# A change to a kernel

A Trainium2 kernel in raw Bass. Each change is traced through the code before it is run; then its result is given, and at the end why.

## The inputs

From the reference program:

~~~python
D_MODEL = 1024
BATCH = 1
SEQ = 256
DEPTH = 2
N_A_LAYERS = DEPTH // 2
N_B_LAYERS = DEPTH - N_A_LAYERS
N_DENSE_LAYERS = (DEPTH + 1) // 2
N_MOE_LAYERS = DEPTH // 2
A_HEADS = 8
A_HEAD_DIM = D_MODEL // A_HEADS
A_WIDTH = A_HEADS * A_HEAD_DIM
A_CHUNK = 32
B_HEADS = 16
B_KV_HEADS = 4
B_GROUP = B_HEADS // B_KV_HEADS
B_HEAD_DIM = D_MODEL // B_HEADS
CMP_BLOCK = 32
CMP_STRIDE = 16
CMP_HIDDEN = 256
SEL_BLOCK = 32
N_SELECT = 8
WINDOW = 512
Q_BLOCK = 64
N_BRANCH = 3
D_FF = 2816
N_EXPERTS = 8
TOP_K = 2
D_FF_EXPERT = 3584
NORM_EPS = 1e-6
SEL_BIG = 1e9
TINY = 1e-30
kernel_name = "yoco_hgrn2_nsa_moe_trunk"
_drawn_inputs = setup_inputs
def setup_inputs(seed: int = 0) -> dict:
    key = jax.random.key(seed)
    ks = jax.random.split(key, 25)
    dh = B_HEAD_DIM
    kv_cols = 6 * B_KV_HEADS * dh
    nsa_cols = B_HEADS * dh + N_BRANCH * B_HEADS
    return {
        "x": _normal(ks[0], (BATCH, SEQ, D_MODEL), 1.0),
        "norm_mix": 1.0 + _normal(ks[1], (DEPTH, D_MODEL), 0.02),
        "norm_ffn": 1.0 + _normal(ks[2], (DEPTH, D_MODEL), 0.02),
        "hgrn_w_in": _normal(ks[3], (N_A_LAYERS, D_MODEL, 4 * A_WIDTH), D_MODEL ** -0.5),
        "hgrn_w_out": _normal(ks[4], (N_A_LAYERS, A_WIDTH, D_MODEL), A_WIDTH ** -0.5),
        "hgrn_g_norm": 1.0 + _normal(ks[5], (N_A_LAYERS, A_HEAD_DIM), 0.02),
        "hgrn_lb_logits": _normal(ks[6], (N_A_LAYERS, A_WIDTH), 0.5),
        "kv_norm": 1.0 + _normal(ks[7], (D_MODEL,), 0.02),
        "kv_w": _normal(ks[8], (D_MODEL, kv_cols), D_MODEL ** -0.5),
        "cmp_pos_k": _normal(ks[9], (CMP_BLOCK, dh), 0.1),
        "cmp_w1_k": _normal(ks[10], (CMP_BLOCK * dh, CMP_HIDDEN), (CMP_BLOCK * dh) ** -0.5),
        "cmp_w2_k": _normal(ks[11], (CMP_HIDDEN, dh), CMP_HIDDEN ** -0.5),
        "cmp_pos_v": _normal(ks[12], (CMP_BLOCK, dh), 0.1),
        "cmp_w1_v": _normal(ks[13], (CMP_BLOCK * dh, CMP_HIDDEN), (CMP_BLOCK * dh) ** -0.5),
        "cmp_w2_v": _normal(ks[14], (CMP_HIDDEN, dh), CMP_HIDDEN ** -0.5),
        "k_norm": 1.0 + _normal(ks[15], (N_BRANCH, dh), 0.02),
        "nsa_w_in": _normal(ks[16], (N_B_LAYERS, D_MODEL, nsa_cols), D_MODEL ** -0.5),
        "nsa_w_out": _normal(ks[17], (N_B_LAYERS, B_HEADS * dh, D_MODEL), (B_HEADS * dh) ** -0.5),
        "nsa_q_norm": 1.0 + _normal(ks[18], (N_B_LAYERS, dh), 0.02),
        "ffn_w_gu": _normal(ks[19], (N_DENSE_LAYERS, D_MODEL, 2 * D_FF), D_MODEL ** -0.5),
        "ffn_w_down": _normal(ks[20], (N_DENSE_LAYERS, D_FF, D_MODEL), D_FF ** -0.5),
        "moe_router": _normal(ks[21], (N_MOE_LAYERS, D_MODEL, N_EXPERTS), D_MODEL ** -0.5),
        "moe_w_gu": _normal(ks[22], (N_MOE_LAYERS, N_EXPERTS, D_MODEL, 2 * D_FF_EXPERT), D_MODEL ** -0.5),
        "moe_w_down": _normal(ks[23], (N_MOE_LAYERS, N_EXPERTS, D_FF_EXPERT, D_MODEL), D_FF_EXPERT ** -0.5),
    }
def setup_inputs(seed=0):
    import zlib
    import numpy as np
    out = dict(_drawn_inputs(seed))
    spreads = {}
    factors = {'hgrn_g_norm': 3.165,
     'kv_norm': 5.166,
     'cmp_pos_k': 5.886,
     'k_norm': 4.073,
     'nsa_q_norm': 8.0,
     'cmp_pos_v': 7.895}
    for name, (base, spread) in spreads.items():
        noise = np.random.default_rng([zlib.crc32(name.encode()), seed]).standard_normal(out[name].shape)
        drawn = base * np.exp(spread * noise) if base else spread * noise
        out[name] = __import__('jax').numpy.asarray(drawn.astype(out[name].dtype))
    for name, factor in factors.items():
        out[name] = (out[name] * factor).astype(out[name].dtype)
    return out
~~~

## The kernel

This version passes the check below. Parts that the changes do not touch are left out, as marked.

~~~python
from contextlib import ExitStack
import concourse.bass as bass
import numpy as np
from concourse import mybir
F32 = mybir.dt.float32
F32R = mybir.dt.float32r
BF16 = mybir.dt.bfloat16
U8 = mybir.dt.uint8
I32 = mybir.dt.int32
ALU = mybir.AluOpType
ACT = mybir.ActivationFunctionType
AX = mybir.AxisListType
P = 128
T, D = 256, 1024
TB, KD = T // P, D // P
NH_A, DH_A = 8, 128
NH, NG, GRP, DH = 16, 4, 4, 64
DA = DH + 2
FF, FFE, NE = 2816, 3584, 8
CB, CS, NCMP, CH = 32, 16, 15, 256
EPS, TINY, NEG = 1e-6, 1e-30, -1e30
SLOTS = 7
ARENA = 16384
ITEM = 4096
N_HGRN_IN, N_HGRN_OUT, N_GU, N_DOWN, N_KV, N_CMP, N_Q, N_OUT = 8, 2, 11, 6, 3, 2, 2, 2
I_HOUT = N_HGRN_IN
I_GU = I_HOUT + N_HGRN_OUT
I_DOWN = I_GU + N_GU
I_KV = I_DOWN + N_DOWN
I_CMP = I_KV + N_KV
I_Q = I_CMP + N_CMP
I_OUT = I_Q + N_Q
I_MOE = I_OUT + N_OUT
HALF, RAWS, PARTS = ITEM // 2, 7, 3
NCH = FFE // 512
PER_E = 3 * NCH
# ... lines 37 to 42 stand in the diff
QT_BANK = ((4, 5), (2, 3), (4, 5), (4, 5))
UNITS = 12
OUT_BANK = (0, 1, 4, 5)
DOWN_BANK = (6, 7, 2, 3)
ROWS = 2 * P
# ... lines 48 to 59 left out
G_MIX0, G_MIX1, G_FFN0, G_FFN1, G_KV, G_HG = 0, 8, 16, 24, 32, 40
# ... lines 61 to 70 left out
    for tb in range(TB):
# ... lines 72 to 101 left out
def trunk(nc, x, norm_mix, norm_ffn, hgrn_w_in, hgrn_w_out, hgrn_g_norm, kv_norm, kv_w,
# ... lines 103 to 105 left out
    with ExitStack() as ctx:
# ... lines 107 to 111 left out
        ring = sb("ring", [P, SLOTS, ITEM])
# ... lines 113 to 116 left out
        xT = sb("xT", [P, KD, T])
# ... lines 118 to 121 left out
        gain = sb("gain", [P, 48])
        gnar = sb("gnar", [P, 4])
        small = sb("small", [P, 512])
        at_arena = -(-nc.sbuf_base // 32) * 32
        arena = sb("arena", [P, ARENA])
        bank = ctx.enter_context(nc.psum_tensor("bank", [P, 8, 512], F32))
# ... lines 128 to 140 left out
        def over(name, shape, at):
            return nc.alloc_sbuf_tensor_at(name, shape, F32R, offset=at)
        raw = ring[:, 1:5, :].rearrange("p s n -> p (s n)")[:, 0:RAWS * HALF].rearrange("p (s n) -> p s n", s=RAWS)
        w_hi = [over(f"w_hi{n}", [P, HALF], at0 + 4 * (ITEM + (RAWS + n) * HALF)) for n in range(PARTS)]
        w_lo = [over(f"w_lo{n}", [P, HALF], at0 + 4 * (ITEM * 6 + n * HALF if n < 2 else 0)) for n in range(PARTS)]
        x_hi, x_lo = (over(f"x_{n}", [P, KD, P], at_xT + 4 * i * KD * P) for i, n in enumerate(("hi", "lo")))
        t_hi, t_lo = (over(f"t_{n}", [P, 2, 4, P], at_arena + 4 * (ARENA - 2048 + 1024 * i)) for i, n in enumerate(("hi", "lo")))
        ring_lo = [over(f"ring_lo{n}", [P, ITEM], at0 + 4 * n * ITEM) for n in range(SLOTS)]
        f_xhi, f_xlo = over("f_xhi", [P, KD, T], at_xs), over("f_xlo", [P, KD, T], at_xT)
# ... lines 150 to 155 stand in the diff
        a_x, a_ql, a_kl = A(NH_A, T), A(NH_A, T), A(NH_A, T)
        a_st = A(2, TB, 4, P)
        a_v = A(TB, D)
        a_so = xT[:, 0:4, :].rearrange("p k t -> p (k t)").rearrange("p (g j t) -> p g j t", g=2, j=4)
        a_sg = xs
        a_oT = arena[:, 4 * 2048:5 * 2048].rearrange("p (k t) -> p k t", k=KD)
        a_on = arena[:, 3 * 2048:4 * 2048].rearrange("p (b n) -> p b n", b=TB)
        a_sq = arena[:, 5 * 2048:6 * 2048].rearrange("p (b n) -> p b n", b=4)
        A = Area(2 * N_GU * T)
        f_sl = A(4, 256)
        f_hm = A(2, TB, 256)
        A = Area()
        b_xk = A(KD, T)
# ... lines 169 to 176 left out
        U = A.at
# ... lines 178 to 181 left out
        b_w2 = A(2, 2, DH)
        b_pos = A(P)
# ... lines 184 to 187 left out
        b_wg = A(KD, 48)
        b_p = b_xk.rearrange("p k t -> p (k t)").rearrange("p (u n) -> p u n", u=2)
        A = Area(U + 2 * 8 * DA + 512)
# ... lines 191 to 193 left out
        A = Area()
# ... lines 195 to 211 left out
        b_zero = arena[:, U + 4096:U + 4096 + 512]
        x_rows = nc.dram_tensor("x_rows", [NE * ROWS, D], F32, kind="Internal").ap()
        y_rows = nc.dram_tensor("y_rows", [NE * ROWS, D], F32, kind="Internal").ap()
        slot_full = [sem(f"slot_full{s}") for s in range(SLOTS)]
        q_used, q_hi, q_lo, f_x_ok, f_h_ok = (sem(n) for n in ("q_used", "q_hi", "q_lo", "f_x_ok", "f_h_ok"))
        x_in, const_in, gain_in, misc_in, wr_in = (sem(n) for n in ("x_in", "const_in", "gain_in", "misc_in", "wr_in"))
# ... lines 218 to 220 left out
        xT_ps, xT_dve, xT_act = sem("xT_ps"), sem("xT_dve"), sem("xT_act")
# ... lines 222 to 227 left out
        sg_ready, res_ps = sem("sg_ready"), sem("res_ps")
# ... lines 229 to 231 left out
        kv_ps, kv_sq, kv_ss, kv_rs, kv_norm_ok, kv_raw = (
            sem(n) for n in ("kv_ps", "kv_sq", "kv_ss", "kv_rs", "kv_norm_ok", "kv_raw"))
# ... lines 234 to 238 left out
        q_ps, q_sq, q_ss, q_rs, qa_ready, qT_ps, qT_ready = (
            sem(n) for n in ("q_ps", "q_sq", "q_ss", "q_rs", "qa_ready", "qT_ps", "qT_ready"))
# ... lines 241 to 249 left out
        zero_made, x_zero, idx_ready, P_ready, x_put, x_full, x_ps, x_hi_ok, x_lo_ok = (
            sem(n) for n in ("zero_made", "x_zero", "idx_ready", "P_ready", "x_put", "x_full", "x_ps", "x_hi_ok", "x_lo_ok"))
# ... lines 252 to 259 left out
        S_SS, S_MS, S_RS = 0, 8, 16
# ... lines 261 to 267 left out
        S_NEG = 450
# ... lines 269 to 278 left out
        def inverse(i, tb):
            at = S_SS + 3 * (2 * i + tb) + 2
# ... lines 281 to 283 left out
        def halves(v, m):
            return v.rearrange("p n t -> p (n t)").rearrange("p (b w m) -> p b w m", w=2, m=m)
        def full(i):
            return 32 * (i // SLOTS + 1)
        def quarter_used(d):
            n, a = divmod(d, 4)
            if n < N_GU:
                return (gu_ps, 2 * n + 2) if a == 3 else (q_used, 3 * n + a + 1)
            return q_used, 3 * N_GU + d - 4 * N_GU + 1
# ... lines 293 to 298 stand in the diff
            if i < I_GU:
                return res_ps, (i - I_HOUT) + 3
            if i < I_DOWN:
                return gu_ps, 2 * (i - I_GU) + 2
            if i < I_KV - 1:
                return quarter_used(4 * (i - I_GU) + 3)
# ... lines 305 to 311 stand in the diff
                return q_ps, i - I_Q + 3
            return res_ps, 8 + (i - I_OUT) + 3
        def gu_item(c, half):
            return half if c == 0 else 3 * c - 1 + half
# ... lines 316 to 330 left out
        def _(sp):
            sp.dma_start(h[:, 0, :], x[0, 0:P, :]).then_inc(x_in, 16)
            sp.dma_start(h[:, 1, :], x[0, P:T, :]).then_inc(x_in, 16)
            i = 0
            def load(parts):
                nonlocal i
                if i >= SLOTS:
                    sp.wait_ge(*left(i - SLOTS))
                for dst, src in parts:
                    sp.dma_start(dst, src).then_inc(slot_full[i % SLOTS], 16)
# ... lines 341 to 360 left out
            for c in range(N_KV):
                load(columns(kv_w, c * 512))
            for a in range(N_CMP):
                dst = slot(i).rearrange("p (j c) -> p j c", j=16)
                load([(dst[DH * kv:DH * kv + DH, :, :],
                       w1[a * 16 * DH:(a + 1) * 16 * DH, :].rearrange("(j d) c -> d j c", d=DH))
# ... lines 367 to 372 stand in the diff
            def halves_of(e, E, first, last):
                for s in range(first, last):
                    (_, kind, c), a = expert_items[s // 2], s % 2
                    if not (isinstance(E, int) and HALVES * E + s < RAWS):
                        sp.wait_ge(lo_ready, E * HALVES + (s - RAWS + 1))
                    if kind == "down":
# ... lines 379 to 383 left out
                    dst = raw[:, s % RAWS, :].rearrange("p (k c) -> p k c", c=D if kind == "down" else 512)
                    sp.dma_start(dst, src).then_inc(raw_full[s % RAWS], 16)
            def all_experts(E0):
                halves_of(0, E0, 0, RAWS)
                with sp.Fori(0, NE - 1) as e:
# ... lines 389 to 401 stand in the diff
            with sp.If(most > P):
                all_experts(NE)
                sp.wait_ge(h_ready, 13)
            for j in range(4):
                half, tb = divmod(j, 2)
                sp.wait_ge(sc_taken, j + 1)
                sp.dma_start(out[0, P * tb:P * tb + P, 512 * half:512 * half + 512],
                             h[:, tb, 512 * half:512 * half + 512]).then_inc(out_done, 16)
            sp.wait_ge(out_done, 64)
        @block.gpsimd
        def _(pool):
# ... lines 413 to 438 left out
                inverse_rms(S_O + 12 * j, 4, DH_A, oss_ready, j + 1, ors_ready)
            norm(1)
            norm(2)
            for tb in range(TB):
# ... lines 443 to 448 stand in the diff
                           b_zero.unsqueeze(1).broadcast_to([P, 2, 512])).then_inc(y_out, 16)
            for j in range(4):
                inverse_rms(S_K + 12 * j, 4, DH, kv_ss, j + 1, kv_rs)
            for n in range(4):
                inverse_rms(S_Q + 24 * n, 8, DH, q_ss, n + 1, q_rs)
                if n == 0:
                    inverse_rms(S_C, 1, DH, kc_ss, 1, kc_rs)
# ... lines 456 to 458 left out
            def stored(e, E, q):
                pool.wait_ge(y_ready, E + (2 + q))
                pool.dma_start(rows(y_rows, e, q), m_y).then_inc(y_out, 16)
# ... lines 462 to 467 left out
            def all_experts(E0, q):
                if q:
                    pool.wait_ge(x_ps, 2 * E0)
                    pool.dma_start(m_xg, rows(x_rows, 0, q)).then_inc(x_full, 16)
                with pool.Fori(0, NE - 1) as e:
                    E = e + E0
                    pool.wait_ge(x_ps, E * 2 + 2)
                    pool.dma_start(m_xg, rows(x_rows, e + 1, q)).then_inc(x_full, 16)
# ... lines 476 to 479 left out
            pool.wait_ge(x_zero, 64)
# ... lines 481 to 498 left out
        def _(act):
# ... lines 500 to 542 left out
            for n in range(9):
# ... lines 544 to 557 left out
                if n < 8:
                    act.wait_ge(proj_ready, 9 + n)
                    it, tb = divmod(n % 4, 2)
# ... lines 561 to 568 left out
            def o_turned(j):
                tb, grp = divmod(j, 2)
                act.wait_ge(oT_ps, j + 1)
                act.activation(a_oT[:, 4 * grp:4 * grp + 4, P * tb:P * tb + P],
                               bank[:, 4 + j, :].rearrange("p (k t) -> p k t", k=4),
                               ACT.Copy, scale=gain[:, G_HG:G_HG + 1]).then_inc(oT_act, 1)
# ... lines 575 to 583 left out
            def round_to(n):
                for d in range(quarters[0], min(n, N_QUART)):
                    act.wait_ge(slot_full[(I_GU + d // 4) % SLOTS], full(I_GU + d // 4))
                    if d >= F_PARTS:
                        act.wait_ge(*quarter_used(d - F_PARTS))
                    act.activation(f_whi[d % F_PARTS][:, :], quarter(d)[0], ACT.Copy).then_inc(q_hi, 1)
# ... lines 590 to 592 left out
            for j in range(4):
                tb, k0 = j // 2, 4 * (j % 2)
                act.wait_ge(xT_ps, 5 + j)
# ... lines 596 to 598 left out
                last.then_inc(f_x_ok, 1)
                if j % 2:
                    squared(1, tb, 2 * tb + 2, junk)
            for n in range(N_GU + 1):
                round_to(min(4 * n + 6, 4 * N_GU + F_PARTS))
                if n < N_GU:
                    for j in (2 * n, 2 * n + 1):
# ... lines 606 to 609 left out
                        act.activation(f_sl[:, j % 4, :], bank[:, j % 4, 0:256], ACT.Silu,
                                       scale=inverse(1, j % 2)).then_inc(sl_ready, 1)
                if n:
                    act.wait_ge(hT_ps, n)
                    act.activation(f_hhi[:, 2 * n - 2:2 * n, :].rearrange("p b t -> p (b t)"), bank[:, 4 + (n - 1) % 2, :],
                                   ACT.Copy).then_inc(f_h_ok, 1)
            round_to(N_QUART)
            def shared_turned(j, g0, dst):
                tb, k0 = j // 2, 4 * (j % 2)
                act.wait_ge(xT_ps, 9 + j)
                for k in range(k0, k0 + 4):
# ... lines 621 to 639 stand in the diff
                    act.activation(b_raw[:, tb, 0:512].rearrange("p (g v d) -> p v g d", v=2, g=NG),
                                   bank[:, KV_BANK[j], :].rearrange("p (v g d) -> p v g d", v=2, g=NG),
                                   ACT.Copy, scale=inverse(2, tb)).then_inc(kv_raw, 1)
                else:
                    if j > 2:
                        act.wait_ge(kv_ss, j - 2)
                    step(act.activation(b_v[:, it - 1, tb, :], bank[:, KV_BANK[j], 256:512], ACT.Copy,
# ... lines 647 to 652 stand in the diff
            act.wait_ge(gate_ps, 2)
            for tb in range(TB):
                act.wait_ge(neg_ok, tb + 1)
                act.activation(b_gate[:, tb, :], bank[:, 6, 64 * tb:64 * tb + 48], ACT.Exp,
                               scale=small[:, S_NEG + tb:S_NEG + tb + 1]).then_inc(gate_exp, 1)
            def q_square(n):
                act.wait_ge(q_ps, n + 1)
# ... lines 660 to 663 left out
                act.activation(b_sq[:, :], bank[:, Q_BANK[n], :], ACT.Square, scale=inverse(2, n // 2)).then_inc(q_sq, 1)
# ... lines 665 to 678 left out
            def turned_copied(u):
# ... lines 680 to 682 left out
                act.activation(b_pT[:, u % 2, 4:8, :], bank[:, 5, :].rearrange("p (n t) -> p n t", n=4),
                               ACT.Copy).then_inc(pT_act, 1)
            def heads_copied(tb, g):
                act.wait_ge(heads_ps, NG * tb + g + 1)
                act.activation(xT[:, 2 * g:2 * g + 2, P * tb:P * tb + P],
                               heads_bank(g).rearrange("p (k t) -> p k t", k=2), ACT.Copy).then_inc(heads_ok, 1)
# ... lines 689 to 733 left out
            def gathered(half, G, b=7):
                act.wait_ge(x_ps, G * 2 + (half + 1))
                for k in range(4 * half, 4 * half + 4):
                    last = act.activation(x_hi[:, k, :], bank[:, b, P * (k % 4):P * (k % 4) + P], ACT.Copy,
                                          scale=gain[:, G_FFN1 + k:G_FFN1 + k + 1])
# ... lines 739 to 795 left out
        def _(dve):
# ... lines 797 to 841 left out
            for n in range(1, 9):
                m = LEVELS[n]
                for grp in range(2):
                    hs = slice(4 * grp, 4 * grp + 4)
                    c_, x_, q_, k_, ql, kl = (halves(v[:, hs, :], m) for v in (a_c, a_x, a_q, a_k, a_ql, a_kl))
# ... lines 847 to 850 left out
                for grp in range(2):
                    take_pairs(n - 1, grp)
                    hs = slice(4 * grp, 4 * grp + 4)
                    c_, x_, q_, k_, ql, kl = (halves(v[:, hs, :], m) for v in (a_c, a_x, a_q, a_k, a_ql, a_kl))
# ... lines 855 to 864 left out
            for j in range(4):
# ... lines 866 to 875 left out
                dve.tensor_tensor(d3, d3, small[:, st + 8:st + 12].unsqueeze(2).broadcast_to([P, 4, DH_A]),
                                  ALU.mult).then_inc(on_ready, 1)
            quarters = [0]
            def rest_to(n):
                for d in range(quarters[0], min(n, N_QUART)):
                    dve.wait_ge(q_hi, d + 1)
                    dve.tensor_tensor(quarter(d)[1], quarter(d)[0], f_whi[d % F_PARTS][:, :].bitcast(F32),
                                      ALU.subtract).then_inc(q_lo, 1)
                quarters[0] = n
            rest_to(F_PARTS)
            def residual(first, j):
                tb, half = divmod(j, 2)
                dve.wait_ge(res_ps, first + j + 1)
# ... lines 889 to 891 left out
            def inner_low(j):
                tb, k0 = j // 2, 4 * (j % 2)
                dve.wait_ge(f_x_ok, j + 1)
# ... lines 895 to 899 left out
                last.then_inc(xT_dve, 1)
# ... lines 901 to 908 left out
            for n in range(N_GU + 1):
                rest_to(min(4 * n + 6, 4 * N_GU + F_PARTS))
                if n < N_GU:
                    for tb in range(TB):
# ... lines 913 to 916 left out
                        dve.scalar_tensor_tensor(f_hm[:, n % 2, tb, :], bank[:, j % 4, 256:512], inverse(1, tb),
                                                 f_sl[:, j % 4, :], ALU.mult, ALU.mult).then_inc(hm_ready, 1)
                if n:
                    dve.wait_ge(f_h_ok, n)
                    dve.tensor_tensor(f_hlo[:, 2 * n - 2:2 * n, :].rearrange("p b t -> p (b t)"), bank[:, 4 + (n - 1) % 2, :],
                                      f_hhi[:, 2 * n - 2:2 * n, :].rearrange("p b t -> p (b t)").bitcast(F32),
                                      ALU.subtract).then_inc(hT_ready, 1)
            rest_to(N_QUART)
            def shared_turned(j, g0, dst):
                tb, k0 = j // 2, 4 * (j % 2)
                dve.wait_ge(xT_ps, 9 + j)
                for k in range(k0, k0 + 4):
# ... lines 929 to 942 stand in the diff
                                  AX.X, ALU.add).then_inc(ss, 1)
                dve.wait_ge(rs, j + 1)
                dve.scalar_tensor_tensor(dst[:, :, 0:DH], src.rearrange("p (n d) -> p n d", n=n), inverse(2, j % 2),
                                         small[:, st + 2 * n:st + 3 * n].unsqueeze(2).broadcast_to([P, n, DH]),
                                         ALU.mult, ALU.mult)
                dve.tensor_copy(dst[:, :, DH:DA], pos).then_inc(told, 1)
# ... lines 949 to 955 left out
            def key_turned(j):
                br, tb = divmod(j, 2)
                dve.wait_ge(kT_ps, j + 1)
                dve.tensor_scalar(b_kT[0:DA, br, :, P * tb:P * tb + P],
                                  bank[0:DA, KT_BANK[j], :].rearrange("p (g t) -> p g t", g=NG),
                                  gnar[0:DA, GK + 1 + br:GK + 2 + br], None, ALU.mult).then_inc(kT_ready, 1)
# ... lines 962 to 965 left out
            def query_normed(n):
                it, tb = n % 2, n // 2
# ... lines 968 to 974 left out
                dve.scalar_tensor_tensor(dst[:, :, 0:DH], bank[:, Q_BANK[n], :].rearrange("p (n d) -> p n d", n=8),
                                         inverse(2, tb), small[:, st + 16:st + 24].unsqueeze(2).broadcast_to([P, 8, DH]),
                                         ALU.mult, ALU.mult)
                dve.tensor_copy(dst[:, :, DH:DA], pos.rearrange("p (n w) -> p n w", w=2)).then_inc(qa_ready, 1)
            def query_turned(n):
                it, tb = n % 2, n // 2
                for a in range(2):
                    dve.wait_ge(qT_ps, 2 * n + a + 1)
                    hh = 8 * it + 4 * a
# ... lines 984 to 992 stand in the diff
                                bank[:, 2 + tb, :].rearrange("p (g t) -> p g t", g=NG)).then_inc(cT_ready, 1)
            dve.wait_ge(pos_ps, 1)
            dve.tensor_copy(b_posT, bank[:, 1, 0:CB]).then_inc(pos_ready, 1)
# ... lines 996 to 1001 stand in the diff
                    src = b_cT[:, g, CS * par:CS * par + 32 * k].rearrange("p (i j) -> p j i", j=32)
# ... lines 1003 to 1014 stand in the diff
                last = dve.tensor_copy(
                    b_hid[:, kv, :, :].rearrange("p n (g c) -> p n g c", g=NG)[:, :, :, 0:NCMP],
                    bank[:, 3, 256 * kv:256 * kv + 256].rearrange("p (n x) -> p n x", n=2)[:, :, 0:NG * NCMP]
# ... lines 1018 to 1028 left out
            dve.tensor_copy(b_kca[:, DH:DA], cf[:, C_CPOS:C_CPOS + 2]).then_inc(kca_ready, 1)
# ... lines 1030 to 1035 left out
            dve.tensor_scalar(b_kc[0:DA, :], bank[0:DA, 3, 0:P], gnar[0:DA, GK:GK + 1], None,
                              ALU.mult).then_inc(kcT_ready, 1)
# ... lines 1038 to 1043 left out
            def compressed_masked(tb):
# ... lines 1045 to 1047 left out
                dve.tensor_tensor(b_cp, bank[:, 5, :].rearrange("p (n c) -> p n c", n=NH),
                                  cf[:, C_CMASK + 32 * tb:C_CMASK + 32 * tb + 32].unsqueeze(1)
                                  .broadcast_to([P, NH, 32]), ALU.add).then_inc(cs_taken, 1)
                dve.wait_ge(cs_taken, tb + 1)
            def compressed_shifted(tb):
# ... lines 1053 to 1055 left out
                dve.tensor_tensor(b_cp, b_cp, small[:, st:st + 16].unsqueeze(2).broadcast_to([P, NH, 32]),
                                  ALU.subtract).then_inc(cs_shift, 1)
            def compressed_probs(tb):
# ... lines 1059 to 1066 left out
                dve.tensor_tensor(b_cp, b_cp, small[:, st + 16:st + 32].unsqueeze(2).broadcast_to([P, NH, 32]),
                                  ALU.mult).then_inc(cp_ready, 1)
# ... lines 1069 to 1101 left out
            def added(j):
                tb, half = divmod(j, 2)
# ... lines 1104 to 1301 left out
        def _(pe):
            mm, tp = nc.tensor.matmul, nc.tensor.transpose
# ... lines 1304 to 1316 left out
            def arrived(i):
                pe.wait_ge(slot_full[i % SLOTS], full(i))
            def cols(i):
                return slot(i).rearrange("p (k c) -> p k c", k=KD)
# ... lines 1321 to 1360 left out
            for n in range(9):
                if n < 8:
                    it, tb = divmod(n, 2)
# ... lines 1364 to 1423 left out
            def gu_quarter(n, a):
                wh, wl = parts(4 * n + a, 512)
                for kind, (x_, w) in enumerate(((f_xhi, wh), (f_xlo, wh), (f_xhi, wl))):
                    if kind == 2:
                        pe.wait_ge(q_lo, 4 * n + a + 1)
# ... lines 1429 to 1436 left out
            def down_quarter(f):
                wh, wl = parts(4 * N_GU + f, D)
# ... lines 1439 to 1441 left out
                for kind, tb, c in order:
                    if (kind, tb, c) == (2, 0, 0):
                        pe.wait_ge(q_lo, 4 * N_GU + f + 1)
                    x_, w = ((f_hhi, wh), (f_hlo, wh), (f_hhi, wl))[kind]
                    last = mm(bank[:, DOWN_BANK[2 * tb + c], :], x_[:, f, P * tb:P * tb + P], w[:, 0, 512 * c:512 * c + 512],
                              start=f == 0 and kind == 0, stop=f == 2 * N_GU - 1 and kind == 2)
                    if f == 2 * N_GU - 1 and kind == 2:
                        last.then_inc(res_ps, 1)
# ... lines 1450 to 1460 left out
            for n in range(N_GU):
                if n >= 2:
                    pe.wait_ge(hm_ready, 2 * n - 2)
                for a in range(4):
# ... lines 1465 to 1467 left out
                    if n == 0 and a == 2:
                        pe.wait_ge(xT_dve, 6)
# ... lines 1470 to 1474 left out
                    inner_turn(N_GU)
                if f % 2 == 0:
                    pe.wait_ge(hT_ready, f // 2 + 1)
                down_quarter(f)
# ... lines 1479 to 1491 stand in the diff
                for g in range(NG):
# ... lines 1493 to 1504 stand in the diff
                for g in range(NG):
                    last = tp(bank[:, 2 + tb, P * g:P * g + P], b_raw[:, tb, P * g:P * g + P], ident)
                last.then_inc(cT_ps, 1)
            tp(bank[:, 1, 0:CB], b_pos[0:CB, :], ident[0:CB, 0:CB]).then_inc(pos_ps, 1)
# ... lines 1509 to 1533 left out
            for kv in range(2):
                pe.wait_ge(hs_ready, kv + 1)
                for half in range(2):
                    n = 2 * kv + half
# ... lines 1538 to 1550 stand in the diff
                for a in range(2):
                    for hh in range(4):
                        last = tp(bank[0:DA, QT_BANK[n][a], P * hh:P * hh + P], b_aug[:, n % 2, 4 * a + hh, :], ident)
                    last.then_inc(qT_ps, 1)
# ... lines 1555 to 1622 left out
            def out_half(j, ks=range(KD)):
                tb, c = divmod(j, 2)
                arrived(I_OUT + c)
                for k in ks:
                    last = mm(bank[:, OUT_BANK[j], :], xT[:, k, P * tb:P * tb + P], cols(I_OUT + c)[:, k, :],
                              start=k == 0, stop=k == KD - 1)
                    if k == KD - 1:
                        last.then_inc(res_ps, 1)
# ... lines 1631 to 1633 left out
            for kv in range(2):
                for half in range(2):
                    last = mm(bank[:, 2, DH * kv:DH * kv + DH], b_hid[:, kv, half, :], b_w2[:, kv, half, :],
                              start=half == 0, stop=half == 1)
                last.then_inc(kvc_ps, 1)
            pe.wait_ge(kT_ready, 4)
            query(1)
            pe.wait_ge(kca_ready, 1)
# ... lines 1642 to 1662 stand in the diff
                if u + 2 < UNITS:
                    pe.wait_ge(p_ready, u + 1)
                    if u + 2 == 2 * NG:
                        pe.wait_ge(qT_ready, 8)
# ... lines 1667 to 1740 left out
            def product(dst, s, E, hi, lo, width, start, stop, told=None):
                pe.wait_ge(hi_ready, E * HALVES + (s + 1))
                wh, wl = part_of(s, w_hi), part_of(s, w_lo)
# ... lines 1744 to 1746 left out
                for k, n, b in order:
                    if (k, n, b) == (0, 2, 0):
                        pe.wait_ge(lo_ready, E * HALVES + (s + 1))
                    x_, w = ((hi, wh), (lo, wh), (hi, wl))[n]
# ... lines 1751 to 1757 left out
            def wide(c, up, E):
                for a in range(2):
                    if c == 0 and up == 0:
                        pe.wait_ge(x_lo_ok, E * 2 + (a + 1))
                    ks = range(4 * a, 4 * a + 4)
# ... lines 1763 to 1846 left out
        args.append(nc.dram_tensor(name, a.shape, mybir.dt.from_np(a.dtype), kind="ExternalInput").ap())
# ... lines 1848 to 1851 left out
~~~

## The check

Each version is built for the chip and then run in the instruction-level simulator with its race detector on. The run must end, and the outputs must be finite and agree with the reference within bounds. A version can fail by a data race, a semaphore race, a deadlock, NaN or inf, wrong values, a read of memory that it has not written, or a refusal by the build. The simulator fills memory that was never written with NaN and refuses most reads of bytes that still belong to an earlier tile.

## Change 1, to the kernel above

~~~diff
--- before.py
+++ after.py
@@ -37,6 +37,8 @@
 HALVES = 2 * PER_E
 QUART, F_PARTS = ITEM // 4, 3
 N_QUART = 4 * N_GU + FF // P
+N_PLACE = ((6, 0), (6, 2), (0, 0), (0, 2), (1, 0), (1, 2), (6, 0))
+N_PLACE_FREE = (2, 2, 4, 4, 6, 6, 4)
 KV_BANK = (4, 5, 6, 7, 0, 1)
 KT_BANK = (6, 7, 0, 1)
 Q_BANK = (0, 1, 6, 7)
@@ -150,6 +152,10 @@
         f_hlo, f_hhi = over("f_hlo", [P, 2 * N_GU, T], at_arena), over("f_hhi", [P, 2 * N_GU, T], at_arena + 4 * (2 * N_GU * T + 2048))
         f_whi = [over(f"f_whi{n}", [P, QUART], at_arena + 4 * (ARENA - (n + 1) * QUART)) for n in range(F_PARTS)]
         assert 4 * N_GU * T + 2048 + F_PARTS * QUART <= ARENA
+        n_arena = [over(f"n_arena{n}", [P, QUART], at_arena + 4 * at) for n, at in enumerate((2048, 9600, 10624))]
+        n_xhi, n_xlo = over("n_xhi", [P, KD, T], at_arena), over("n_xlo", [P, KD, T], at_arena + 4 * 6144)
+        q_xhi = ring_lo[6][:, 2 * QUART:4 * QUART].rearrange("p (k t) -> p k t", k=KD)
+        q_xlo = ring_lo[0][:, 0:2 * QUART].rearrange("p (k t) -> p k t", k=KD)
         ident = cf[:, C_ID:C_ID + P]
         A = Area()
         a_q, a_k, a_c = A(NH_A, T), A(NH_A, T), A(NH_A, T)
@@ -293,6 +299,23 @@
         def quarter(d):
             s, a = (I_GU + d // 4) % SLOTS, slice(QUART * (d % 4), QUART * (d % 4) + QUART)
             return ring[:, s, a], ring_lo[s][:, a]
+        def n_item(s):
+            return I_KV + s // 4 if s < 4 * N_KV else I_Q + s // 4 - N_KV
+        def n_quarter(s):
+            i, a = n_item(s) % SLOTS, slice(QUART * (s % 4), QUART * (s % 4) + QUART)
+            return ring[:, i, a], ring_lo[i][:, a]
+        def n_high(s):
+            if s < 6:
+                return (f_whi + n_arena)[s][:, :]
+            i, a = N_PLACE[s // 2 - 3]
+            a += s % 2
+            return ring_lo[i][:, QUART * a:QUART * a + QUART]
+        def n_free(s):
+            if s < 2:
+                return quarter_used(N_QUART - F_PARTS + s)
+            if s < 6:
+                return res_ps, 8
+            return kv_ps, N_PLACE_FREE[s // 2 - 3]
         def left(i):
             if i < I_HOUT:
                 return proj_ready, 2 * i + 2
@@ -305,7 +328,7 @@
             if i < I_KV:
                 return res_ps, 8
             if i < I_CMP:
-                return kv_ps, 2 * (i - I_KV) + 2
+                return q_ps, 4
             if i < I_Q:
                 return hid_ps, 2
             if i < I_OUT:
@@ -367,6 +390,12 @@
                       for kv, w1 in enumerate((cmp_w1_k, cmp_w1_v))])
             for c in range(N_Q):
                 load(columns(nsa_w_in[0], c * 512))
+            sp.wait_ge(zero_made, 1)
+            for a in range(2):
+                sp.dma_start(x_rows.rearrange("(n p) c -> p n c", p=P)[:, :, 512 * a:512 * a + 512],
+                             b_zero.unsqueeze(1).broadcast_to([P, 2 * NE, 512])).then_inc(x_zero, 16)
+                sp.dma_start(y_rows.rearrange("(n q p) c -> q p n c", q=2, p=P)[1, :, :, 512 * a:512 * a + 512],
+                             b_zero.unsqueeze(1).broadcast_to([P, NE, 512])).then_inc(x_zero, 16)
             for c in range(N_OUT):
                 load(columns(nsa_w_out[0], c * 512))
             assert i == I_MOE
@@ -389,13 +418,7 @@
                     halves_of(e, e + E0, RAWS, HALVES)
                     halves_of(e + 1, e + (E0 + 1), 0, RAWS)
                 halves_of(NE - 1, E0 + NE - 1, RAWS, HALVES)
-            sp.wait_ge(zero_made, 1)
-            for a in range(2):
-                sp.dma_start(x_rows.rearrange("(n p) c -> p n c", p=P)[:, :, 512 * a:512 * a + 512],
-                             b_zero.unsqueeze(1).broadcast_to([P, 2 * NE, 512])).then_inc(x_zero, 16)
-                sp.dma_start(y_rows.rearrange("(n q p) c -> q p n c", q=2, p=P)[1, :, :, 512 * a:512 * a + 512],
-                             b_zero.unsqueeze(1).broadcast_to([P, NE, 512])).then_inc(x_zero, 16)
-            sp.wait_ge(*left(I_Q))
+            sp.wait_ge(q_ps, 4)
             all_experts(0)
             sp.wait_ge(route_ready, 3)
             most = sp.value_load(flag[0:1, 0:1], min_val=0, max_val=T)
@@ -443,6 +466,7 @@
                 pool.wait_ge(rs_ready, 5 + tb)
                 pool.tensor_scalar(small[:, S_NEG + tb:S_NEG + tb + 1], inverse(2, tb), -1.0, None,
                                    ALU.mult).then_inc(neg_ok, 1)
+            pool.wait_ge(kv_ps, 2)
             pool.memset(b_zero, 0.0).then_inc(zero_made, 1)
             pool.wait_ge(zero_made, 1)
             pool.dma_start(y_rows[(NE - 1) * ROWS:(NE - 1) * ROWS + P, :].rearrange("p (a c) -> p a c", a=2),
@@ -621,19 +645,55 @@
                     last = act.activation(dst[:, k, P * tb:P * tb + P], bank[:, j, P * (k - k0):P * (k - k0) + P],
                                           ACT.Copy, scale=gain[:, g0 + k:g0 + k + 1])
                 last.then_inc(xT_act, 1)
-            shared_turned(1, G_KV, b_xk)
-            shared_turned(3, G_KV, b_xk)
+            def weight_high(*ss):
+                for s in ss:
+                    i = n_item(s)
+                    act.wait_ge(slot_full[i % SLOTS], full(i))
+                    act.wait_ge(*n_free(s))
+                    act.activation(n_high(s), n_quarter(s)[0], ACT.Copy).then_inc(q_hi, 1)
+            def rows_high(j):
+                tb, k0 = j // 2, 4 * (j % 2)
+                act.wait_ge(res_ps, 8)
+                act.wait_ge(xT_ps, 9 + j)
+                for k in range(k0, k0 + 4):
+                    last = act.activation(n_xhi[:, k, P * tb:P * tb + P], bank[:, j, P * (k - k0):P * (k - k0) + P],
+                                          ACT.Copy, scale=gain[:, G_KV + k:G_KV + k + 1])
+                last.then_inc(f_x_ok, 1)
+            def query_rows_high(half):
+                act.wait_ge(kv_ps, 6)
+                act.wait_ge(xT_dve, 12)
+                act.wait_ge(xT_act, 4)
+                act.activation(q_xhi[:, 4 * half:4 * half + 4, :], xT[:, 4 * half:4 * half + 4, :],
+                               ACT.Copy).then_inc(f_x_ok, 1)
+            weight_high(0, 1)
+            rows_high(0)
+            rows_high(1)
+            weight_high(2)
+            rows_high(2)
+            weight_high(3)
+            rows_high(3)
             squared(2, 0, 6)
             squared(2, 1, 8)
+            weight_high(4, 5)
+            act.wait_ge(xT_dve, 8)
             shared_turned(1, G_MIX1, xT)
+            act.wait_ge(xT_dve, 10)
             shared_turned(3, G_MIX1, xT)
-            act.dma_start(b_pos[0:CB, 0:DH], cmp_pos_k).then_inc(misc_in, 16)
-            act.dma_start(b_pos[0:CB, DH:2 * DH], cmp_pos_v).then_inc(misc_in, 16)
-            for kv, w2 in enumerate((cmp_w2_k, cmp_w2_v)):
-                act.dma_start(b_w2[:, kv, :, :], w2.rearrange("(b p) d -> p b d", p=P)).then_inc(misc_in, 16)
-            act.dma_start(b_wg, nsa_w_in[0, :, D:D + 48].rearrange("(k p) c -> p k c", p=P)).then_inc(misc_in, 16)
             for j in range(6):
                 it, tb = divmod(j, 2)
+                if j == 1:
+                    weight_high(6, 7)
+                if j == 2:
+                    act.dma_start(b_pos[0:CB, 0:DH], cmp_pos_k).then_inc(misc_in, 16)
+                    act.dma_start(b_pos[0:CB, DH:2 * DH], cmp_pos_v).then_inc(misc_in, 16)
+                    for kv, w2 in enumerate((cmp_w2_k, cmp_w2_v)):
+                        act.dma_start(b_w2[:, kv, :, :], w2.rearrange("(b p) d -> p b d", p=P)).then_inc(misc_in, 16)
+                    act.dma_start(b_wg, nsa_w_in[0, :, D:D + 48].rearrange("(k p) c -> p k c", p=P)).then_inc(misc_in, 16)
+                    weight_high(8, 9)
+                if j == 3:
+                    weight_high(10, 11)
+                if j == 4:
+                    weight_high(12, 13)
                 act.wait_ge(kv_ps, j + 1)
                 act.wait_ge(rs_ready, 5 + tb)
                 if it == 0:
@@ -647,6 +707,10 @@
                                         scale=inverse(2, tb)))
                     act.activation(b_sq[:, 0:256], bank[:, KV_BANK[j], 0:256], ACT.Square,
                                    scale=inverse(2, tb)).then_inc(kv_sq, 1)
+            query_rows_high(0)
+            weight_high(14, 15)
+            query_rows_high(1)
+            weight_high(16, 17, 18, 19)
             for kv in range(2):
                 act.wait_ge(hid_ps, kv + 1)
                 act.activation(b_hs[0:NG * NCMP, kv, :], bank[0:NG * NCMP, 4 + kv, 0:CH], ACT.Silu).then_inc(hs_ready, 1)
@@ -929,14 +993,41 @@
                     last = dve.tensor_scalar(dst[:, k, P * tb:P * tb + P], bank[:, j, P * (k - k0):P * (k - k0) + P],
                                              gain[:, g0 + k:g0 + k + 1], None, ALU.mult)
                 last.then_inc(xT_dve, 1)
+            def weight_low(*ss):
+                for s in ss:
+                    dve.wait_ge(q_hi, N_QUART + s + 1)
+                    dve.tensor_tensor(n_quarter(s)[1], n_quarter(s)[0], n_high(s).bitcast(F32),
+                                      ALU.subtract).then_inc(q_lo, 1)
+            def rows_low(j):
+                tb, k0 = j // 2, 4 * (j % 2)
+                dve.wait_ge(f_x_ok, 4 + j + 1)
+                for k in range(k0, k0 + 4):
+                    last = dve.scalar_tensor_tensor(n_xlo[:, k, P * tb:P * tb + P],
+                                                    bank[:, j, P * (k - k0):P * (k - k0) + P],
+                                                    gain[:, G_KV + k:G_KV + k + 1],
+                                                    n_xhi[:, k, P * tb:P * tb + P].bitcast(F32), ALU.mult, ALU.subtract)
+                last.then_inc(xT_dve, 1)
+            def query_rows_low(half):
+                ks = slice(4 * half, 4 * half + 4)
+                dve.wait_ge(f_x_ok, 8 + half + 1)
+                dve.tensor_tensor(q_xlo[:, ks, :], xT[:, ks, :], q_xhi[:, ks, :].bitcast(F32),
+                                  ALU.subtract).then_inc(xT_dve, 1)
+            weight_low(0)
             residual(4, 0)
             residual(4, 1)
-            shared_turned(0, G_KV, b_xk)
             residual(4, 2)
             residual(4, 3)
-            shared_turned(2, G_KV, b_xk)
+            weight_low(1)
+            rows_low(0)
+            rows_low(1)
+            weight_low(2)
+            rows_low(2)
+            weight_low(3)
+            rows_low(3)
             shared_turned(0, G_MIX1, xT)
+            weight_low(4, 5)
             shared_turned(2, G_MIX1, xT)
+            weight_low(6, 7)
             def normed(j, n, width, job_sem, ss, rs, st, src, dst, told, pos):
                 dve.wait_ge(job_sem, j + 1)
                 dve.tensor_reduce(small[:, st:st + n], b_sq[:, 0:n * width].rearrange("p (n d) -> p n d", n=n),
@@ -984,9 +1075,12 @@
                     dve.tensor_scalar(b_qT[0:DA, hh:hh + 4, P * tb:P * tb + P],
                                       bank[0:DA, QT_BANK[n][a], :].rearrange("p (n t) -> p n t", n=4),
                                       gnar[0:DA, GQ:GQ + 1], None, ALU.mult).then_inc(qT_ready, 1)
+            dve.wait_ge(kv_ps, 2)
             dve.memset(b_hid, 0.0).then_inc(init_ok, 1)
             dve.memset(b_vc, 0.0).then_inc(init_ok, 1)
+            weight_low(8, 9)
             key_normed(0)
+            weight_low(10, 11)
             for tb in range(TB):
                 dve.wait_ge(cT_ps, tb + 1)
                 dve.tensor_copy(b_cT[:, :, P * tb:P * tb + P],
@@ -996,6 +1090,7 @@
             key_normed(1)
             dve.wait_ge(cT_ready, 2)
             dve.wait_ge(pos_ready, 1)
+            dve.wait_ge(kv_ps, 4)
             for g in range(NG):
                 for par in range(2):
                     k = (NCMP + 1 - par) // 2
@@ -1003,12 +1098,19 @@
                     dst = b_cin[:, :, g, par:NCMP:2]
                     last = dve.tensor_tensor(dst, src, b_posT.unsqueeze(2).broadcast_to([P, CB, k]), ALU.add)
             last.then_inc(cin_ready, 1)
+            weight_low(12, 13)
+            dve.wait_ge(kv_ps, 6)
             key_turned(0)
             key_normed(2)
             key_turned(1)
+            query_rows_low(0)
+            weight_low(14, 15)
             key_normed(3)
+            query_rows_low(1)
+            weight_low(16, 17)
             key_turned(2)
             key_turned(3)
+            weight_low(18, 19)
             dve.wait_ge(init_ok, 2)
             dve.wait_ge(hsT_ps, 2)
             for kv in range(2):
@@ -1479,13 +1581,27 @@
             for j in range(4):
                 pe.wait_ge(h_ready, 5 + j)
                 turn_block(h, j // 2, 4 * (j % 2), j, xT_ps)
+            def halves_of_item(s):
+                high, low = [], []
+                for d in (s, s + 1):
+                    for v, to in ((n_high(d), high), (n_quarter(d)[1], low)):
+                        to += [v[:, 512 * k:512 * k + 512] for k in range(2)]
+                return high, low
             def shared(j):
                 it, tb = divmod(j, 2)
-                if tb == 0:
-                    arrived(I_KV + it)
-                for k in range(KD):
-                    last = mm(bank[:, KV_BANK[j], :], b_xk[:, k, P * tb:P * tb + P], cols(I_KV + it)[:, k, :],
-                              start=k == 0, stop=k == KD - 1)
+                for a in range(2):
+                    s = 4 * it + 2 * a
+                    pe.wait_ge(q_hi, N_QUART + s + 2)
+                    pe.wait_ge(f_x_ok, 4 + 2 * tb + a + 1)
+                    wh, wl = halves_of_item(s)
+                    for kind, (x_, w) in enumerate(((n_xhi, wh), (n_xhi, wl), (n_xlo, wh))):
+                        if kind == 1:
+                            pe.wait_ge(q_lo, N_QUART + s + 2)
+                        if kind == 2:
+                            pe.wait_ge(xT_dve, 6 + 2 * tb + a + 1)
+                        for k in range(4 * a, 4 * a + 4):
+                            last = mm(bank[:, KV_BANK[j], :], x_[:, k, P * tb:P * tb + P], w[k % 4],
+                                      start=k == 0 and kind == 0, stop=k == KD - 1 and kind == 2)
                 last.then_inc(kv_ps, 1)
             def key_turn(j):
                 pe.wait_ge(kv_norm_ok, j + 1)
@@ -1493,12 +1609,9 @@
                     last = tp(bank[0:DA, KT_BANK[j], P * g:P * g + P], b_aug[:, j % 2, g, :], ident)
                 last.then_inc(kT_ps, 1)
             for j in range(4):
-                if j < 2:
-                    pe.wait_ge(xT_dve, 7 + j)
-                    pe.wait_ge(xT_act, 3 + j)
                 shared(j)
-            pe.wait_ge(xT_dve, 10)
-            pe.wait_ge(xT_act, 6)
+            pe.wait_ge(xT_dve, 12)
+            pe.wait_ge(xT_act, 4)
             pe.wait_ge(misc_in, 80)
             pe.wait_ge(kv_raw, 2)
             for tb in range(TB):
@@ -1538,13 +1651,22 @@
                     last = tp(bank[:, 3, P * n:P * n + NG * NCMP], b_hs[0:NG * NCMP, kv, P * half:P * half + P],
                               ident[0:NG * NCMP, 0:NG * NCMP])
                 last.then_inc(hsT_ps, 1)
-            def query(n, ks=range(KD)):
+            def query(n, halves=(0, 1)):
                 it, tb = n % 2, n // 2
-                arrived(I_Q + it)
-                for k in ks:
-                    last = mm(bank[:, Q_BANK[n], :], xT[:, k, P * tb:P * tb + P], cols(I_Q + it)[:, k, :],
-                              start=k == 0, stop=k == KD - 1)
-                    if k == KD - 1:
+                for a in halves:
+                    s = 4 * N_KV + 4 * it + 2 * a
+                    pe.wait_ge(q_hi, N_QUART + s + 2)
+                    pe.wait_ge(f_x_ok, 8 + a + 1)
+                    wh, wl = halves_of_item(s)
+                    for kind, (x_, w) in enumerate(((q_xhi, wh), (q_xlo, wh), (q_xhi, wl))):
+                        if kind == 1:
+                            pe.wait_ge(xT_dve, 12 + a + 1)
+                        if kind == 2:
+                            pe.wait_ge(q_lo, N_QUART + s + 2)
+                        for k in range(4 * a, 4 * a + 4):
+                            last = mm(bank[:, Q_BANK[n], :], x_[:, k, P * tb:P * tb + P], w[k % 4],
+                                      start=k == 0 and kind == 0, stop=k == KD - 1 and kind == 2)
+                    if a:
                         last.then_inc(q_ps, 1)
             def query_turn(n):
                 pe.wait_ge(qa_ready, n + 1)
@@ -1642,21 +1764,21 @@
             tp(bank[0:DA, 3, 0:P], b_kca, ident).then_inc(kcT_ps, 1)
             pe.wait_ge(gate_exp, 2)
             query_turn(0)
-            query(2, range(0, 4))
+            query(2, (0,))
             pe.wait_ge(kcT_ready, 1)
             query_turn(1)
-            query(2, range(4, 8))
+            query(2, (1,))
             pe.wait_ge(qT_ready, 4)
             compressed_scores(0)
             scores(0, range(4))
             compressed_scores_turn(0)
             scores(1, range(4))
-            query(3, range(0, 4))
+            query(3, (0,))
             pe.wait_ge(p_ready, 1)
             scores(2, range(4))
             pe.wait_ge(cs_taken, 1)
             turn(0)
-            query(3, range(4, 8))
+            query(3, (1,))
             copied(0)
             compressed_turn(0)
             for u in range(1, UNITS):
~~~

### Trace

1. Hunks in order.
- Constants `N_PLACE`, `N_PLACE_FREE`.
- F32R aliases `n_arena` (arena 2048, 9600, 10624), `n_xhi` (arena 0..2047), `n_xlo` (6144..8191), `q_xhi` (slot 6, quarters 2-3), `q_xlo` (slot 0, quarters 0-1).
- Helpers `n_item`, `n_quarter`, `n_high`, `n_free`.
- `left` for KV items becomes `q_ps, 4`.
- SP: zero DMAs move before the `N_OUT` loads; `sp.wait_ge(q_ps, 4)` precedes `all_experts(0)`.
- Pool: `kv_ps, 2` before the `b_zero` memset.
- ACT: `weight_high`, `rows_high`, `query_rows_high`; misc DMAs move to j == 2.
- DVE: `weight_low`, `rows_low`, `query_rows_low`, three `kv_ps` waits.
- PE: `shared` and `query` become three-kind F32R groups; `xT_dve`/`xT_act` counts change.

2. Slots. I_GU=10, I_DOWN=21, I_KV=27, I_CMP=30, I_Q=32, I_OUT=34, I_MOE=36. Modulo 7: KV 6,0,1; CMP 2,3; Q 4,5; OUT 6,0. N_QUART=44+22=66. High parts: s0-2 `f_whi`, s3-5 `n_arena`, s6,7 slot 6 q0,q1; s8,9 slot 6 q2,q3; s10-13 slot 0 q0-q3; s14-17 slot 1 q0-q3; s18,19 slot 6 q0,q1.

3. Does a high part overwrite a live low part? Slot 6 lows (item 27) are read by `shared(0)`, `shared(1)`; s6-9 wait `kv_ps` 2. Slot 0 lows by `shared(2,3)`; s10-13 wait 4. Slot 1 by `shared(4,5)`; s14-17 wait 6. s18,19 replace s6,7 (read by `shared(2,3)`) and wait 4. `q_xhi` replaces s8,9 and `q_xlo` replaces s10,11, both read by `shared(4,5)`; `query_rows_high` waits `kv_ps, 6` and `query_rows_low` follows it through `f_x_ok` 9, 10. Matmuls complete in program order (the Trainium skill, TensorE: Matmul & The Clock Gate), so each count covers its readers. No overlap found.

4. Arena. `f_hlo` 0..5631, `f_sl`/`f_hm` 5632..7679, `f_hhi` 7680..13311, `f_whi` 13312..16383. `n_xhi`, `n_xlo`, `n_arena` lie over these; `rows_high` and s2-5 wait `res_ps, 8`, the end of the last `down_quarter`. s0,1 wait `quarter_used(63)`, `(64)`, the users of `f_whi[0]`, `[1]`. `b_xk` is first, so later B buffers start at 2048; their offsets are left out. The `kv_ps` 2 and 4 waits on memsets, `b_cin` and the misc DMAs (ACT has passed `kv_ps` 2 at j == 1) match the lifetimes of s0, s1 and s4,5 (`kv_ps` 2 for s0, s1, 4 for s4,5). Whether `n_xlo`, live until `kv_ps` 6, meets `b_zero` or `b_cin` depends on `U` and the buffer offsets, which are left out. `b_p` aliases `n_xhi` and is written after scores, later on PE than `shared(5)`.

5. Counts. `f_x_ok`: 4 in the FFN, 5-8 `rows_high`, 9-10 query; waits `4+2*tb+a+1` and `8+a+1` agree. `xT_dve`: 6 before (`pe.wait_ge(xT_dve, 6)`), `rows_low` 7-10, `shared_turned` 11,12, query 13,14; agrees. `xT_act`: old waits 3,4 for G_KV and 6 total give base 2, now 4. `q_hi`/`q_lo` rise in order s=0..19 on one engine each, base 66. All single-producer.

6. Banks 0-3. ACT `rows_high(j)` then DVE `rows_low(j)` via `f_x_ok`. ACT `shared_turned(1)` waits `xT_dve` 8, `(3)` waits 10; DVE reads banks 0, 2 after its own `rows_low`. `squared` reads are left out. PE rewrites these banks after `xT_dve` 12, `xT_act` 4. `xT` writes lie over `f_xlo`, finished before `res_ps` 8. Ordered.

7. Early cycle? DVE `weight_low(0)` precedes `residual(4,0)`; it needs item 27, whose load waits `left(20)` = `gu_ps` 22, and `quarter_used(63)`, both independent of the residuals. `weight_high(2)` itself waits for item 27 and `res_ps` 8. Items 28, 29 wait `left(21)`, `left(22)`, down quarters. None.

8. KV loop. ACT j=0: needs `kv_ps` 1 (s0-3 done), copies `b_raw`. j=1: high(6,7) at `kv_ps` 2, `kv_raw` 2. `shared(2)` needs s4-7 lows; DVE low(6,7) precedes the memsets. j=2: high(8,9), square at `kv_ps` 3. j=3: high(10,11) at 4, `kv_ss` 1 from `key_normed(0)`, reached after low(8,9). DVE low(10,11), then `cT_ps`: PE waits `xT_dve` 12, `misc_in` 80 (issued at j=2), `kv_raw` 2, all met.

9. j=4: high(12,13) needs item 32, whose load waits `left(25)` = `quarter_used(63)`; met. DVE after `cin_ready`: low(12,13), then the new `dve.wait_ge(kv_ps, 6)` before `key_turned(0)`. Does PE need DVE work past that point before `shared(5)`? `shared(4,5)` write banks 0,1 and need only s8-11, done. Bank 1 holds `pos`, read before `key_normed(1)`. If PE places `key_turn(0)` (bank 6) before `shared(5)` it needs `kv_norm_ok` only. The order of lines 1509-1533 is left out. The added wait also keeps `b_kT` writes clear of `n_xlo`.

10. ACT tail. `query_rows_high(0)`, high(14,15), `(1)`, high(16..19), then `hid_ps`. s16-19 need item 33, load waits `left(26)` = `res_ps` 8. DVE low(14,15) follows `query_rows_low(0)`; `key_normed(2,3)` need the squares at j=4,5, issued earlier. `query(0)` needs `f_x_ok` 10, `xT_dve` 14, `q_lo` 82; `xT_dve` 14 follows `key_normed(3)` and `key_turned(1)`, which need `kT_ps` 2. Where `query(0)` sits relative to `key_turn(0,1)` is left out. `key_normed(2)` reuses `b_aug[0]`, and `key_turn(0,1)` banks 6,7 are Q banks only for n=2,3. `query(1)` is printed after `kT_ready` 4 and `kvc_ps`; DVE low(18,19) precedes the `hsT_ps` wait and needs only ACT high(19), which precedes the Silu. No printed cycle.

11. SP. Items 34 (slot 6), 35 (slot 0) now wait `q_ps` 4, covering `q_xhi`, `q_xlo`, s12,13,18,19. Does `q_ps` 4 depend on item 34? `query(3,(1,))` comes before the unit loop; `out_half` needs `heads`, produced after turns, so later. The raw slots 1-4 (s14-17, Q items) are loaded after `q_ps` 4. CMP slots 2,3: `hid_ps` precedes `query(1)` on PE. The old `left(I_Q)` = `q_ps` 3 widens to 4. `zero_made` needs `kv_ps` 2, whose items are already issued on SP.

12. `xT` is later overwritten by `heads_copied` on ACT; DVE's read in `query_rows_low` precedes `xT_dve` 14, awaited by `query(0)`, ahead of `heads_ps`. The gate matmul's `xT` read follows `xT_dve` 12, `xT_act` 4.

13. Groups: `start` at k=0, kind 0 (a=0 only), `stop` at k=7, kind 2. `w[k % 4]` spans two quarters of 2x512, matching `cols` with k=4a..4a+3. hi·hi+hi·lo+lo·hi drops only lo·lo. `query(2,(0,))` and `(1,)` hold bank 6 open as the old split did. Same-engine neighbours: low(s) writes its quarter in place, read only after `q_lo`. `rows_low` has one PSUM input; operands start at partition 0.

14. Weighing. No printed line gives a race, cycle or count mismatch. The riskiest new accesses are the arena aliases `n_xlo` and `n_arena` against B buffers whose offsets are unprinted, guarded by `kv_ps` 2, 4, 6, and the slot 6/0 reuse, closed by `return q_ps, 4` in `left`. The forecast is a pass, with an arena race the main remaining risk.

Verdict before the run: it passes the check (chance of passing: 62 in 100).

### Result

The version passed the check. It also gave the right result on a Trainium2 chip.

## Why change 1 passed

A near version failed with a data race:

~~~text
PsumBankConflict: PSUM bank conflict (core 0): Activation READ(bank) and the earlier DVE READ(bank) both use PSUM bank 1, partitions 0-31, and nothing orders them: the earlier instruction is DVE instruction #255 and engine Activation is only synchronized with DVE instructions through #246.
[cut]
~~~

From that version to this one:

~~~diff
--- before.py
+++ after.py
@@ -676,5 +676,7 @@
             squared(2, 1, 8)
             weight_high(4, 5)
+            act.wait_ge(xT_dve, 8)
             shared_turned(1, G_MIX1, xT)
+            act.wait_ge(xT_dve, 10)
             shared_turned(3, G_MIX1, xT)
             for j in range(6):
~~~

The tightest place is PSUM banks 1 and 3. Before the change, ACT read banks 1 and 3 and DVE read banks 0 and 2 in `shared_turned`, so the split by bank kept the engines apart. Now DVE's `rows_low(j)` reads all four banks. ACT reads banks 1 and 3 a second time, in `shared_turned(1, G_MIX1, xT)` and `shared_turned(3, G_MIX1, xT)`.

The rule comes from the Trainium skill, PSUM — Partial Sum Buffer: two engines on one bank and quadrant at once collide, even when both only read, and the readers mostly get wrong data. The message applies the same rule.

`xT_dve` stands at 6 and `rows_low(0..3)` raise it to 7, 8, 9 and 10. So `act.wait_ge(xT_dve, 8)` orders ACT after `rows_low(1)`, and `act.wait_ge(xT_dve, 10)` orders it after `rows_low(3)`.

The near version lacks both waits. There `shared_turned` waits only on `xT_ps`, which PE raises. The pair is likely `shared_turned(1, ...)` against `rows_low(1)`. The nine DVE instructions after #246 through #255 fit `weight_low(1)` plus two groups of four. The matching conflict on bank 3 is not run, and the near version on a chip is not run. The passing version's chip run gave the right result.

The trace in hindsight. Step 6 decided it: it tied the waits on `xT_dve` 8 and 10 to ACT's second reads, using the counts of step 5. Step 14 ranked the arena aliases and the slot reuse as riskiest and left out banks 1 and 3; the near version failed on bank 1.

Several steps rested on left-out lines: step 4 (`U` and the buffer offsets), step 6 (`squared`), and steps 9 and 10 (PE order of `key_turn`, `shared(5)`, `query(0)`). Step 9's remark that the wait keeps `b_kT` clear of `n_xlo` was a guess. The pass settles, for the checked run, that there is no arena race and no cycle; it does not confirm that guess.

To carry over. When a change gives a PSUM bank a reader on a second engine, list every ScalarE and VectorE read of that bank in order, later re-reads included. Find what orders each cross-engine pair that shares a quadrant (here a semaphore), since two reads also collide.
